# Start-up reordering: the first modulation's weight loads, the first two weight splits and the opening RMS norm on the sync, scalar and vector engines

A Trainium2 kernel in raw Bass, reviewed for correctness before it was run.

## The reference

~~~python
import jax
import jax.numpy as jnp
from jax import lax
import numpy as np
D_MODEL = 1024
BATCH = 1
SEQ = 1024
DEPTH = 2
DEC_BATCH = 1
DEC_SEQ = 32
PAST_LEN = 512
CHUNK = 64
HEAD_DIM = 64
HQ_A = 8
HKV_A = 2
G_A = HQ_A // HKV_A
WINDOW_A = 128
NPREV_A = WINDOW_A // CHUNK
H_B = 4
DH_B = 128
CONV_W = 4
H_C = 16
NPREV_C = 8
MAX_REL_C = 256
D_FF = ((8 * D_MODEL + 3 * 256 - 1) // (3 * 256)) * 256
EPS = 1e-6
NEG = -1e30
N_AB = (DEPTH + 1) // 2
N_C = DEPTH // 2
W_A = HQ_A * HEAD_DIM
KV_A = HKV_A * HEAD_DIM
W_B = H_B * DH_B
W_C = H_C * HEAD_DIM
SPLIT_AB = [W_A, W_A + KV_A, W_A + 2 * KV_A, W_A + 2 * KV_A + 2 * W_B, W_A + 2 * KV_A + 3 * W_B,
            W_A + 2 * KV_A + 3 * W_B + H_B, W_A + 2 * KV_A + 3 * W_B + 2 * H_B]
P_AB = W_A + 2 * KV_A + 3 * W_B + 2 * H_B + W_B
kernel_name = 'hybrid_streaming_encoder_step'
def rmsnorm(x, g):
    xf = x.astype(jnp.float32)
    y = xf * lax.rsqrt(jnp.mean(xf * xf, axis=-1, keepdims=True) + EPS)
    return (y * g.astype(jnp.float32)).astype(x.dtype)
def alibi_slopes():
    h = jnp.arange(1, HQ_A + 1, dtype=jnp.float32)
    return jnp.exp2(-8.0 * h / HQ_A).reshape(HKV_A, G_A)
def alibi_bias(slopes, q_pos, k_pos):
    dist = jnp.abs(q_pos[:, None] - k_pos[None, :]).astype(jnp.float32)
    return -slopes[:, :, None, None] * dist
def relpos_bias(table, q_pos, k_pos):
    rel = jnp.clip(q_pos[:, None] - k_pos[None, :], -MAX_REL_C, MAX_REL_C) + MAX_REL_C
    return table.astype(jnp.float32)[:, rel][:, None]
def attend(q, k, v, bias, valid, sinks):
    B, Lq, Hkv, G, d = q.shape
    s = jnp.einsum('bqhgd,bkhd->bhgqk', q, k).astype(jnp.float32) * (d ** -0.5) + bias
    if valid is not None:
        s = jnp.where(valid, s, NEG)
    if sinks is None:
        p = jax.nn.softmax(s, axis=-1)
    else:
        sk = sinks.astype(jnp.float32)[None, :, :, None]
        m = jnp.maximum(s.max(axis=-1), sk)
        p = jnp.exp(s - m[..., None])
        p = p / (p.sum(axis=-1, keepdims=True) + jnp.exp(sk - m)[..., None])
    o = jnp.einsum('bhgqk,bkhd->bqhgd', p.astype(v.dtype), v)
    return o.reshape(B, Lq, Hkv * G * d)
def band_attention_prompt(q, k, v, n_prev, bias_fn, sinks):
    B, S = q.shape[:2]
    nc = S // CHUNK
    pad = n_prev * CHUNK
    band = pad + CHUNK
    kp = jnp.pad(k, ((0, 0), (pad, 0), (0, 0), (0, 0)))
    vp = jnp.pad(v, ((0, 0), (pad, 0), (0, 0), (0, 0)))
    qc = jnp.moveaxis(q.reshape((B, nc, CHUNK) + q.shape[2:]), 1, 0)
    def one_chunk(args):
        c, q_c = args
        start = c * CHUNK
        k_b = lax.dynamic_slice_in_dim(kp, start, band, axis=1)
        v_b = lax.dynamic_slice_in_dim(vp, start, band, axis=1)
        q_pos = start + jnp.arange(CHUNK)
        k_pos = start - pad + jnp.arange(band)
        valid = (k_pos >= 0)[None, :]
        return attend(q_c, k_b, v_b, bias_fn(q_pos, k_pos), valid, sinks)
    out = lax.map(one_chunk, (jnp.arange(nc), qc))
    return jnp.moveaxis(out, 0, 1).reshape(B, S, -1)
def causal_conv(u, buf, w, b):
    T = u.shape[1]
    up = jnp.concatenate([buf.astype(u.dtype), u], axis=1)
    y = up[:, 0:T] * w[0]
    for j in range(1, CONV_W):
        y = y + up[:, j:j + T] * w[j]
    return jax.nn.silu(y + b), up[:, -(CONV_W - 1):]
def mlstm_chunk(state, q, k, v, logi, logf):
    C, n, m = state
    L = q.shape[2]
    b = jnp.cumsum(logf, axis=-1)
    causal = jnp.tril(jnp.ones((L, L), dtype=bool))
    logD = jnp.where(causal, b[..., :, None] - b[..., None, :] + logi[..., None, :], -jnp.inf)
    inter = b + m[..., None]
    m_t = jnp.maximum(inter, logD.max(axis=-1))
    a = jnp.exp(inter - m_t)
    w = jnp.einsum('bhtd,bhsd->bhts', q, k) * jnp.exp(logD - m_t[..., None])
    num = a[..., None] * jnp.einsum('bhvk,bhtk->bhtv', C, q) + jnp.einsum('bhts,bhsv->bhtv', w, v)
    den = a * jnp.einsum('bhk,bhtk->bht', n, q) + w.sum(axis=-1)
    h = num / jnp.maximum(jnp.abs(den), jnp.exp(-m_t))[..., None]
    bL = b[..., -1]
    logw_end = bL[..., None] - b + logi
    m_new = jnp.maximum(bL + m, logw_end.max(axis=-1))
    a_end = jnp.exp(bL + m - m_new)
    w_end = jnp.exp(logw_end - m_new[..., None])
    C_new = a_end[..., None, None] * C + jnp.einsum('bhs,bhsv,bhsk->bhvk', w_end, v, k)
    n_new = a_end[..., None] * n + jnp.einsum('bhs,bhsk->bhk', w_end, k)
    return (C_new, n_new, m_new), h
def mixer_ab(h, j, W, cache):
    B, T, _ = h.shape
    f32 = jnp.float32
    qa, ka, va, qkb, vb, ig, fg, og = jnp.split(h @ W['w_in_ab'][j], SPLIT_AB, axis=-1)
    qa = qa.reshape(B, T, HKV_A, G_A, HEAD_DIM)
    ka = ka.reshape(B, T, HKV_A, HEAD_DIM)
    va = va.reshape(B, T, HKV_A, HEAD_DIM)
    slopes = alibi_slopes()
    sinks = W['sink_a'][j].reshape(HKV_A, G_A)
    bias_fn = lambda qp, kp: alibi_bias(slopes, qp, kp)
    if cache is None:
        out_a = band_attention_prompt(qa, ka, va, NPREV_A, bias_fn, sinks)
        new_k, new_v = ka[:, -WINDOW_A:], va[:, -WINDOW_A:]
        conv_buf = jnp.zeros((B, CONV_W - 1, 2 * W_B), h.dtype)
        state = (jnp.zeros((B, H_B, DH_B, DH_B), f32), jnp.zeros((B, H_B, DH_B), f32), jnp.zeros((B, H_B), f32))
    else:
        ck, cv, s_c, s_n, s_m, conv_buf = cache
        lc = ck.shape[1]
        k_all = jnp.concatenate([ck.astype(ka.dtype), ka], axis=1)
        v_all = jnp.concatenate([cv.astype(va.dtype), va], axis=1)
        q_pos = PAST_LEN + jnp.arange(T)
        k_pos = PAST_LEN - lc + jnp.arange(lc + T)
        out_a = attend(qa, k_all, v_all, bias_fn(q_pos, k_pos), None, sinks)
        new_k, new_v = ka, va
        state = (s_c.astype(f32), s_n.astype(f32), s_m.astype(f32))
    qk_c, conv_new = causal_conv(qkb, conv_buf, W['conv_w_b'][j], W['conv_b_b'][j])
    heads = lambda a: a.reshape(B, T, H_B, DH_B).transpose(0, 2, 1, 3).astype(f32)
    qb = heads(qk_c[..., :W_B])
    kb = heads(qk_c[..., W_B:]) * (DH_B ** -0.5)
    vh = heads(vb)
    bg = W['b_gates_b'][j].astype(f32)
    logi = (ig.astype(f32) + bg[:H_B]).transpose(0, 2, 1)
    logf = jax.nn.log_sigmoid(fg.astype(f32) + bg[H_B:]).transpose(0, 2, 1)
    if cache is None:
        nc = T // CHUNK
        to_chunks = lambda a: jnp.moveaxis(a.reshape(a.shape[:2] + (nc, CHUNK) + a.shape[3:]), 2, 0)
        xs = tuple(to_chunks(a) for a in (qb, kb, vh, logi, logf))
        state, hs = lax.scan(lambda st, x_c: mlstm_chunk(st, *x_c), state, xs)
        hb = jnp.moveaxis(hs, 0, 2).reshape(B, H_B, T, DH_B)
    else:
        state, hb = mlstm_chunk(state, qb, kb, vh, logi, logf)
    hb = hb.transpose(0, 2, 1, 3)
    hb = hb * lax.rsqrt(jnp.mean(hb * hb, axis=-1, keepdims=True) + EPS) * W['hnorm_b'][j].astype(f32).reshape(H_B, DH_B)
    hb = jax.nn.sigmoid(og.astype(f32)) * hb.reshape(B, T, W_B)
    out = jnp.concatenate([out_a, hb.astype(h.dtype)], axis=-1) @ W['w_out_ab'][j]
    return out, (new_k, new_v) + state + (conv_new,)
def mixer_c(h, j, W, cache):
    B, T, _ = h.shape
    q, k, v = jnp.split(h @ W['w_in_c'][j], 3, axis=-1)
    q = q.reshape(B, T, H_C, 1, HEAD_DIM)
    k = k.reshape(B, T, H_C, HEAD_DIM)
    v = v.reshape(B, T, H_C, HEAD_DIM)
    table = W['relbias_c'][j]
    bias_fn = lambda qp, kp: relpos_bias(table, qp, kp)
    if cache is None:
        out = band_attention_prompt(q, k, v, NPREV_C, bias_fn, None)
        new_k, new_v = k[:, -NPREV_C * CHUNK:], v[:, -NPREV_C * CHUNK:]
    else:
        ck, cv = cache
        lc = ck.shape[1]
        k_all = jnp.concatenate([ck.astype(k.dtype), k], axis=1)
        v_all = jnp.concatenate([cv.astype(v.dtype), v], axis=1)
        q_pos = PAST_LEN + jnp.arange(T)
        k_pos = PAST_LEN - lc + jnp.arange(lc + T)
        out = attend(q, k_all, v_all, bias_fn(q_pos, k_pos), None, None)
        new_k, new_v = k, v
    return out @ W['w_out_c'][j], (new_k, new_v)
def swiglu(h, i, W):
    return (jax.nn.silu(h @ W['w_ffn_gate'][i]) * (h @ W['w_ffn_up'][i])) @ W['w_ffn_down'][i]
def trunk(x, c, caches, W):
    ab_states, c_states = [], []
    for i in range(DEPTH):
        mod = jax.nn.silu(c) @ W['w_ada'][i] + W['b_ada'][i]
        sh1, sc1, gt1, sh2, sc2, gt2 = [m[:, None, :] for m in jnp.split(mod, 6, axis=-1)]
        g = W['norm_g'][i]
        h = rmsnorm(x, g[0]) * (1 + sc1) + sh1
        j = i // 2
        if i % 2 == 0:
            cache = None if caches is None else tuple(a[j] for a in caches[:6])
            y, st = mixer_ab(h, j, W, cache)
            ab_states.append(st)
        else:
            cache = None if caches is None else tuple(a[j] for a in caches[6:])
            y, st = mixer_c(h, j, W, cache)
            c_states.append(st)
        x = x + gt1 * rmsnorm(y, g[1])
        h = rmsnorm(x, g[2]) * (1 + sc2) + sh2
        x = x + gt2 * rmsnorm(swiglu(h, i, W), g[3])
    stack = lambda sts: tuple(jnp.stack(s) for s in zip(*sts))
    return x, stack(ab_states) + stack(c_states)
def setup_inputs(seed: int = 0) -> dict:
    key = jax.random.key(seed)
    keys = iter(jax.random.split(key, 40))
    def nrm(shape, scale):
        return jax.random.normal(next(keys), shape, jnp.float32) * scale
    d = D_MODEL
    la = min(WINDOW_A, PAST_LEN)
    lc = min(NPREV_C * CHUNK, PAST_LEN)
    return {
        'x_prompt': nrm((BATCH, SEQ, d), 1.0),
        'x_sample': nrm((DEC_BATCH, DEC_SEQ, d), 1.0),
        'cache_a_k': nrm((N_AB, DEC_BATCH, la, HKV_A, HEAD_DIM), 1.0),
        'cache_a_v': nrm((N_AB, DEC_BATCH, la, HKV_A, HEAD_DIM), 1.0),
        'state_b_c': nrm((N_AB, DEC_BATCH, H_B, DH_B, DH_B), 0.3),
        'state_b_n': nrm((N_AB, DEC_BATCH, H_B, DH_B), 0.3),
        'state_b_m': nrm((N_AB, DEC_BATCH, H_B), 0.5),
        'state_b_conv': nrm((N_AB, DEC_BATCH, CONV_W - 1, 2 * W_B), 1.0),
        'cache_c_k': nrm((N_C, DEC_BATCH, lc, H_C, HEAD_DIM), 1.0),
        'cache_c_v': nrm((N_C, DEC_BATCH, lc, H_C, HEAD_DIM), 1.0),
        'c_prompt': nrm((BATCH, d), 1.0),
        'c_sample': nrm((DEC_BATCH, d), 1.0),
        'w_in_ab': nrm((N_AB, d, P_AB), d ** -0.5),
        'sink_a': nrm((N_AB, HQ_A), 0.5),
        'conv_w_b': nrm((N_AB, CONV_W, 2 * W_B), CONV_W ** -0.5),
        'conv_b_b': nrm((N_AB, 2 * W_B), 0.02),
        'b_gates_b': jnp.concatenate([nrm((N_AB, H_B), 0.1), 3.0 + nrm((N_AB, H_B), 0.5)], axis=-1),
        'hnorm_b': 1.0 + nrm((N_AB, W_B), 0.1),
        'w_out_ab': nrm((N_AB, W_A + W_B, d), (W_A + W_B) ** -0.5),
        'w_in_c': nrm((N_C, d, 3 * W_C), d ** -0.5),
        'relbias_c': nrm((N_C, H_C, 2 * MAX_REL_C + 1), 0.5),
        'w_out_c': nrm((N_C, W_C, d), W_C ** -0.5),
        'w_ada': nrm((DEPTH, d, 6 * d), 0.5 * d ** -0.5),
        'b_ada': nrm((DEPTH, 6 * d), 0.02),
        'norm_g': 1.0 + nrm((DEPTH, 4, d), 0.1),
        'w_ffn_gate': nrm((DEPTH, d, D_FF), d ** -0.5),
        'w_ffn_up': nrm((DEPTH, d, D_FF), d ** -0.5),
        'w_ffn_down': nrm((DEPTH, D_FF, d), D_FF ** -0.5),
    }
def reference(x_prompt, x_sample, cache_a_k, cache_a_v, state_b_c, state_b_n, state_b_m, state_b_conv,
              cache_c_k, cache_c_v, c_prompt, c_sample, w_in_ab, sink_a, conv_w_b, conv_b_b, b_gates_b,
              hnorm_b, w_out_ab, w_in_c, relbias_c, w_out_c, w_ada, b_ada, norm_g, w_ffn_gate, w_ffn_up,
              w_ffn_down):
    W = dict(w_in_ab=w_in_ab, sink_a=sink_a, conv_w_b=conv_w_b, conv_b_b=conv_b_b, b_gates_b=b_gates_b,
             hnorm_b=hnorm_b, w_out_ab=w_out_ab, w_in_c=w_in_c, relbias_c=relbias_c, w_out_c=w_out_c,
             w_ada=w_ada, b_ada=b_ada, norm_g=norm_g, w_ffn_gate=w_ffn_gate, w_ffn_up=w_ffn_up,
             w_ffn_down=w_ffn_down)
    y_prompt, sp = trunk(x_prompt, c_prompt, None, W)
    caches = (cache_a_k, cache_a_v, state_b_c, state_b_n, state_b_m, state_b_conv, cache_c_k, cache_c_v)
    y_sample, ss = trunk(x_sample, c_sample, caches, W)
    pa_k, pa_v, pb_c, pb_n, pb_m, pb_conv, pc_k, pc_v = sp
    sa_k, sa_v, sb_c, sb_n, sb_m, sb_conv, sc_k, sc_v = ss
    return (y_prompt, y_sample, pa_k, pa_v, pb_c, pb_n, pb_m, pb_conv, pc_k, pc_v,
            sa_k, sa_v, sb_c, sb_n, sb_m, sb_conv, sc_k, sc_v)
_drawn_inputs = setup_inputs
def setup_inputs(seed=0):
    import zlib
    import numpy as np
    out = dict(_drawn_inputs(seed))
    spreads = {}
    factors = {'sink_a': 8.0}
    for name, (base, spread) in spreads.items():
        noise = np.random.default_rng([zlib.crc32(name.encode()), seed]).standard_normal(out[name].shape)
        drawn = base * np.exp(spread * noise) if base else spread * noise
        out[name] = jnp.asarray(drawn.astype(out[name].dtype))
    for name, factor in factors.items():
        out[name] = (out[name] * factor).astype(out[name].dtype)
    return out
~~~

## The kernel before

This version passed the check below.

Parts that the change does not touch are left out, as marked.

~~~python
import concourse.bass as bass
from concourse import mybir
from contextlib import ExitStack
import numpy as np
F32 = mybir.dt.float32
F32R = mybir.dt.float32r
ALU = mybir.AluOpType
ACT = mybir.ActivationFunctionType
D = 1024
TP, TS = 1024, 32
T = TP + TS
KD = D // 128
NTT = 3
TW = T // NTT
NBLK = TP // 128
HQ_A, HKV_A, HD = 8, 2, 64
H_B, DH_B = 4, 128
H_C = 16
W_A = HQ_A * HD
W_B = H_B * DH_B
COL_KA, COL_VA = W_A, W_A + 128
COL_QKB = W_A + 256
COL_VB = COL_QKB + 2 * W_B
COL_IG = COL_VB + W_B
COL_FG = COL_IG + H_B
COL_OG = COL_FG + H_B
D_FF = 2816
FF_GROUPS = [5, 5, 4, 4, 4]
PREV_C = 512
MAX_REL = 256
EPS = 1e-6
BIG = 1e30
QSCALE = -(HD ** -0.5)
KSCALE = DH_B ** -0.5
REV = 768
CONV_W = 4
DMA_RING = 2048
UW = 3 + TP + 3 + TS
CW = UW - 3
BW = {"A": 256, "C": 640}
CREDIT = 3
# ... lines 42 to 62 left out
def build(nc, ins, outs):
    I, O = ins, outs
    plan, TILES = tile_plan()
    ctx = ExitStack()
    with ctx:
        def at(name, shape, offset, dt=F32):
            return nc.alloc_sbuf_tensor_at(name, shape, dt, offset=offset)
        HB_ = KD * T * 4
# ... lines 71 to 75 left out
        FFM = max(FF_GROUPS)
# ... lines 77 to 81 left out
        YF = R1 + 6 * T * 4 * 2
        y_ffn = at("y_ffn", [128, KD, T], YF)
        x = at("x", [128, KD, T], YF + HB_)
        XE = YF + 2 * HB_
# ... lines 86 to 88 left out
        SM = XE + 24576
# ... lines 90 to 119 left out
        MX = R1 + 2 * HB_
# ... lines 121 to 152 left out
        SELW = 2 * T + NBLK + 1
# ... lines 154 to 159 left out
        FB = F0 + 4256
# ... lines 161 to 169 left out
        XT = R1
# ... lines 171 to 173 left out
        ADB = KD * 256 * 4
# ... lines 175 to 177 left out
        MS = XE - 10240
# ... lines 179 to 208 left out
        psum = ctx.enter_context(nc.psum_tensor("psum", [128, 8, 512], F32))
# ... lines 210 to 213 left out
        x_spill = nc.dram_tensor("x_spill", [128, KD * T], F32, kind="Internal")
        rev_dram = nc.dram_tensor("rev_dram", [16, REV], F32, kind="Internal")
        bias_dram = nc.dram_tensor("bias_dram", [H_C, 128, 640], F32, kind="Internal")
        def sem(name):
            return ctx.enter_context(nc.semaphore(name))
        par_in, par2_in, misc_in, x_in_sem = sem("par_in"), sem("par2_in"), sem("misc_in"), sem("x_in_sem")
        const_done, rows_t, rows_got = sem("const_done"), sem("rows_t"), sem("rows_got")
        c_ready, ada_done, ada_got, derived = sem("c_ready"), sem("ada_done"), sem("ada_got"), sem("derived")
        ada_copied, ada_t = sem("ada_copied"), sem("ada_t")
        ada_loaded = [sem(f"ada_loaded{i}") for i in range(4)]
# ... lines 224 to 228 left out
        sq_done, ss_done, ms_done, rt_done = sem("sq_done"), sem("ss_done"), sem("ms_done"), sem("rt_done")
        x_new, xn_done, hh_done, hl_done = sem("x_new"), sem("xn_done"), sem("hh_done"), sem("hl_done")
        sqy_done, acc_done = sem("sqy_done"), sem("acc_done")
        spilled, x_loaded = sem("spilled"), sem("x_loaded")
# ... lines 233 to 259 left out
        PAIR = [(tt, par) for tt in range(NTT) for par in range(2)]
        def tt_cols(tt):
            return slice(tt * TW, (tt + 1) * TW)
        def groups(tt):
            if tt < NTT - 1:
# ... lines 265 to 278 left out
        KINDS = {
            "A": dict(n0=0, r0=4, o0=0, pre=0, lag=2, score_bufs=3, fill0=0, probs=probs_a),
            "C": dict(n0=72, r0=4 + 72, o0=8, pre=4, lag=1, score_bufs=2, fill0=5, probs=probs),
        }
        def one_of(i, first=0):
            return slice(first + i, first + i + 1) if isinstance(i, int) else bass.ds(i + first, 1)
        def num_bank(c):
            return 0 if c % 2 else 7
# ... lines 287 to 289 left out
        def _(sp):
            def rows_in(dst, r, src):
                n = src.shape[0]
                sp.dma_start(dst[r:r + n, :], src).then_inc(par_in if dst is prm_in else par2_in, 16)
                return r + n
            v128 = lambda a, pat: a.rearrange(pat, c=128)
            r = rows_in(prm_in, 0, v128(I["c_prompt"], "b (k c) -> (b k) c"))
            r = rows_in(prm_in, r, v128(I["c_sample"], "b (k c) -> (b k) c"))
            r = rows_in(prm_in, r, v128(I["norm_g"], "l n (k c) -> (l n k) c"))
            r = rows_in(prm_in, r, v128(I["conv_w_b"], "l j (k c) -> (l j k) c"))
            r = rows_in(prm_in, r, v128(I["conv_b_b"], "l (k c) -> (l k) c"))
            r = rows_in(prm_in, r, v128(I["hnorm_b"], "l (k c) -> (l k) c"))
            r = rows_in(prm_in, r, I["state_b_n"].rearrange("l b h c -> (l b h) c"))
            assert r == 128
            r = rows_in(prm2_in, 0, v128(I["b_ada"], "l (k c) -> (l k) c"))
            r = rows_in(prm2_in, r, v128(I["state_b_conv"], "l b j (k c) -> (l b j k) c"))
            assert r == 120
            sp.dma_start(ident[:, :], I["ident"]).then_inc(misc_in, 16)
            sp.dma_start(table[:, :], I["relbias_c"][0]).then_inc(rev_ok, 16)
            ada = I["w_ada"].rearrange("l (k p) n -> l p k n", p=128)
            xp = I["x_prompt"].rearrange("o (b p) d -> p (o b) d", p=128)
            for half in range(2):
                sp.dma_start(x_in[:, 4 * half:4 * half + 4, :], xp[:, 4 * half:4 * half + 4, :]).then_inc(x_in_sem, 16)
            sp.dma_start(x_in[0:TS, NBLK, :], I["x_sample"][0]).then_inc(x_in_sem, 16)
            def load(g, parts):
                if not (isinstance(g, int) and g < 2):
                    sp.wait_ge(lo_done, g - 1)
                for dst, src in parts:
                    sp.dma_start(dst, src).then_inc(w_loaded[parts_slot[0]], 16)
            parts_slot = [0]
            def plain(w, slot, cols, kt):
                parts_slot[0] = slot
                cut = {8: (0, 3, 6, 8), 5: (0, 2, 4, 5), 4: (0, 1, 2, 4)}[kt]
                return [(w_raw[:, slot, a:b, :], w[:, a:b, cols]) for a, b in zip(cut, cut[1:])]
            view = lambda a: a.rearrange("(k p) n -> p k n", p=128)
            w_ab = view(I["w_in_ab"][0])
            for i, c in enumerate((COL_KA, COL_VA)):
                load(i, plain(w_ab, i, slice(c, c + 128), KD))
            def ada_load(ring, layer, q, n):
                for u in range(4):
                    sp.wait_ge(ada_done, q * 4 + (n + u + 1))
                    c = bass.ds(q * 1024 + ((n + u) * 256 - layer * 6 * D), 256)
                    sp.dma_start(ring[u][:, :, :], ada[layer][:, :, c]).then_inc(ada_loaded[u], 16)
            with sp.Fori(0, 2) as q:
                ada_load(ada_s, 0, q, 0)
            sp.wait_ge(rev_built, 2)
            sp.dma_start(rev_dram.ap(), rtable[:, :]).then_inc(rev_st, 16)
            sp.wait_ge(rev_st, 16)
            sp.dma_start(bias_dram.ap(), bass.AP(rev_dram, 127, [[REV, H_C], [-1, 128], [1, 640]])).then_inc(toeplitz, 16)
            def q_tile(t):
                g = plan["qa"][0] + t
                slot = g % 2
                parts_slot[0] = slot
                c0, c1 = slice(t * HD, t * HD + HD), slice(t * HD + 256, t * HD + 256 + HD)
                load(g, [(w_raw[:, slot, :, 0:HD], w_ab[:, :, c0]),
                         (w_raw[:, slot, 0:4, HD:128], w_ab[:, 0:4, c1]),
                         (w_raw[:, slot, 4:8, HD:128], w_ab[:, 4:8, c1])])
            def gates_tile():
                g = plan["gates"][0]
                parts_slot[0] = g % 2
                load(g, [(w_raw[:, g % 2, :, 0:4], w_ab[:, :, COL_IG:COL_IG + 4]),
                         (w_raw[:, g % 2, :, 32:36], w_ab[:, :, COL_FG:COL_FG + 4]),
                         (w_raw[:, g % 2, :, 64:68], w_ab[:, :, COL_FG:COL_FG + 4])])
            def head_tile(h, i):
                g0 = plan["heads"][0]
                c = (COL_QKB, COL_QKB + W_B, COL_VB, COL_OG, COL_QKB + 128)[i]
                load(h * 4 + (g0 + i), plain(w_ab, (g0 + i) % 2, bass.ds(h * 128 + c, 128) if not isinstance(h, int)
                                             else slice(h * 128 + c, h * 128 + c + 128), KD))
            q_tile(0)
            q_tile(1)
            ada_load(ada_m, 0, 0, 8)
            q_tile(2)
            ada_load(ada_m, 0, 0, 12)
            q_tile(3)
            with sp.Fori(1, 3) as q:
                ada_load(ada_m, 0, q, 12)
            ada_load(ada_m, 1, 3, 12)
            gates_tile()
            with sp.Fori(4, 6) as q:
                ada_load(ada_m, 1, q, 12)
            head_tile(0, 0)
            with sp.Fori(6, 9) as q:
                ada_load(ada_m, 1, q, 12)
            with sp.Fori(0, H_B - 1) as hd:
                for i in range(1, 5):
                    head_tile(hd, i)
            for i in range(1, 4):
                head_tile(H_B - 1, i)
            def out_tiles(layer):
                g0 = plan[f"out{layer}"][0]
                w = view(I["w_out_c"][0]) if layer else None
                with sp.Fori(0, KD // 2) as j:
                    for par in range(2):
                        slot = (g0 + par) % 2
                        c = bass.ds(j * 256 + par * 128, 128)
                        if layer:
                            parts = plain(w, slot, c, KD)
                        else:
                            parts_slot[0] = slot
# ... lines 389 to 392 left out
                            parts = [(w_raw[0:HD, slot, 0:4, :], lo_h[:, :, c]),
                                     (w_raw[HD:128, slot, 0:4, :], hi_h[:, :, c]),
                                     (w_raw[:, slot, 4:8, :], rest[:, :, c])]
                        load(j * 2 + (g0 + par), parts)
            def ffn_tiles(layer):
                wg, wu = view(I["w_ffn_gate"][layer]), view(I["w_ffn_up"][layer])
                f0 = 0
                for n, ff in enumerate(FF_GROUPS):
                    g0 = plan[f"gu{layer}{n}"][0]
                    with sp.Fori(0, ff) as f:
                        c = bass.ds(f * 128 + f0 * 128, 128)
                        load(f * 2 + g0, plain(wg, g0 % 2, c, KD))
                        load(f * 2 + (g0 + 1), plain(wu, (g0 + 1) % 2, c, KD))
                    wd = view(I["w_ffn_down"][layer][f0 * 128:(f0 + ff) * 128, :])
                    g0 = plan[f"down{layer}{n}"][0]
                    with sp.Fori(0, KD // 2) as j:
                        for par in range(2):
                            load(j * 2 + (g0 + par), plain(wd, (g0 + par) % 2, bass.ds(j * 256 + par * 128, 128), ff))
                    f0 += ff
            out_tiles(0)
            ffn_tiles(0)
            w_c = view(I["w_in_c"][0])
            g0 = plan["qkv"][0]
            with sp.Fori(0, KD // 2) as j:
                for i in range(6):
                    c = bass.ds(j * 256 + (i // 3) * 128 + (i % 3) * D, 128)
                    load(j * 6 + (g0 + i), plain(w_c, (g0 + i) % 2, c, KD))
            out_tiles(1)
            ffn_tiles(1)
            for b in range(NBLK + 1):
                sp.wait_ge(yt_read, b + 1)
                n = qrows(b)
                dst = O["y_prompt"][0, b * 128:(b + 1) * 128, :] if b < NBLK else O["y_sample"][0]
                sp.dma_start(dst, y_out[b % 2][0:n, :]).then_inc(y_st[b % 2], 16)
            sp.wait_ge(y_st[0], 16 * (NBLK // 2 + 1))
            sp.wait_ge(y_st[1], 16 * (NBLK // 2))
        @block.gpsimd
        def _(pool):
# ... lines 431 to 447 left out
            with pool.Fori(0, 4) as t:
                for e in range(2):
                    pool.wait_ge(scores_read, t * 18 + CREDIT)
                    apart(pool)
                    pool.dma_start(neg_bias[:, e, 0:256].unsqueeze(1), I["alibi"].rearrange("h p c -> p h c")[:, bass.ds(t + e * 4, 1), :]
                                   ).then_inc(bias_raw[e], 16)
            pool.wait_ge(ol_done, one(8))
# ... lines 455 to 463 left out
            with pool.Fori(0, H_B) as h:
                for i in range(2):
                    pool.wait_ge(evac_act, h * 12 + (CREDIT + plan["heads"][2] + 3 * (i + 1)))
                    apart(pool)
                    for name, c in (("pb_conv", TP), ("sb_conv", UW - 3)):
                        dst = O[name][0, 0].rearrange("j f -> f j")
                        pool.dma_start(dst[bass.ds(h * 128 + i * W_B, 128), :], u_in[i][:, c:c + 3]).then_inc(conv_stored, 16)
                pool.wait_ge(conv_stored, h * 64 + 64)
                pool.sem_inc(conv_free, 1)
                pool.wait_ge(memT_read, one(h + 1))
                apart(pool)
                for i, (nc_, nn) in enumerate((("pb_c", "pb_n"), ("sb_c", "sb_n"))):
                    dst = O[nc_][0, 0].rearrange("h v k -> v h k")
                    pool.dma_start(dst[:, bass.ds(h, 1), :], mem_out[:, i, 0:128]).then_inc(state_st, 16)
                    dst = O[nn][0, 0].rearrange("h k -> k h")
                    pool.dma_start(dst[:, bass.ds(h, 1)], mem_out[:, i, 128:129]).then_inc(state_st, 16)
                pool.wait_ge(state_st, h * 64 + 64)
                pool.sem_inc(state_free, 1)
# ... lines 482 to 490 left out
            def bias_c(hp, e, first=False):
                if not first:
                    pool.wait_ge(scores_read, hp * 18 + (CREDIT + 72 - 18 + 9 * (e + 1)))
                    apart(pool)
                pool.dma_start(neg_bias[:, e, :].unsqueeze(1), bias_dram.ap().rearrange("h p c -> p h c")[:, bass.ds(hp * 2 + e, 1), :]).then_inc(bias_raw[e], 16)
                pool.wait_ge(bias_raw[e], hp * 16 + (64 + 16))
                apart(pool)
                nc.gpsimd.memset(neg_bias[0:64, e, 576:640], BIG)
                nc.gpsimd.memset(neg_bias[64:128, e, 0:64], BIG).then_inc(bias_ok[e], 1)
            def caches_c(hp, par):
                for name, dst, s in (("cache_c_k", cache_k, ck_in), ("cache_c_v", cache_v, cv_in)):
                    src = I[name][0, 0].rearrange("(b p) h d -> p b (h d)", p=128)
                    pool.dma_start(dst[par][:, :, :], src[:, :, bass.ds(hp * 128, 128)]).then_inc(s[par], 16)
            def stores_c(hp):
                pool.wait_ge(t_read, hp * 22 + (76 + 4))
                apart(pool)
                for pn, sn, src in (("pc_k", "sc_k", k_out), ("pc_v", "sc_v", v_tok[:, 4:9, :])):
                    dst = O[pn][0, 0].rearrange("(b p) h d -> p b (h d)", p=128)
                    pool.dma_start(dst[:, :, bass.ds(hp * 128, 128)], src[:, 0:4, :]).then_inc(kv_stored, 16)
                    dst = O[sn][0, 0].rearrange("p h d -> p (h d)")
                    pool.dma_start(dst[:, bass.ds(hp * 128, 128)], src[0:TS, 4, :]).then_inc(kv_stored, 16)
            def pair_c(hp, par, last):
                if not last:
# ... lines 514 to 532 left out
        def _(pe):
# ... lines 534 to 614 left out
            def attention(kind, it, q, k, kct, vt, vc, par, fill, pre):
                c = KINDS[kind]
                N = lambda n: it * 18 + (c["n0"] + n)
                R = lambda n: it * (18 + c["pre"]) + (c["r0"] + c["pre"] + n)
# ... lines 619 to 833 left out
            def pair(hp, par, last):
                c = KINDS["C"]
                R = lambda n: hp * 22 + (c["r0"] + n)
# ... lines 837 to 878 left out
        def _(act):
            A = nc.scalar.activation
            for s in (decay_done, kvx_done, num_read, memT_read, conv_in):
                act.sem_inc(s, 1)
            act.sem_inc(evac_act, CREDIT)
            def split_hi(g, slot):
                if not (isinstance(g, int) and g < 2):
                    act.wait_ge(proj_done, g * 3 - 3)
                act.wait_ge(w_loaded[slot], loads(g, slot))
                A(w_hi[:, slot], w_raw[:, slot], ACT.Copy).then_inc(hi_done, 1)
            def loads(g, slot):
                return (g - slot) * 24 + 48
            def split_next(g, slot):
                if isinstance(g, int) and g + 2 >= TILES:
                    return
                split_hi(g + 2, slot)
            act.wait_ge(rows_t, 1)
            A(prm[:, :], bank(0, 128), ACT.Copy).then_inc(rows_got, 1)
            act.drain()
            A(silu_c[:, :, :].rearrange("p k r -> p r k"), prm[:, 0:16].rearrange("p (r k) -> p r k", r=2), ACT.Silu).then_inc(c_ready, 1)
            act.wait_ge(rows_t, 2)
            A(prm2[:, :], bank(1, 120), ACT.Copy).then_inc(rows_got, 1)
            for k in range(KD):
                act.wait_ge(xt_done, 3 * k + 1)
                A(x[:, k, 0:512], bank(0), ACT.Copy).then_inc(xt_act, 1)
            def square(n, tt):
                if n:
                    act.wait_ge(x_new, 3 * (n // 2 - 1) + tt + 1)
                A(norm_buf[:, :, tt_cols(tt)], x[:, :, tt_cols(tt)], ACT.Square).then_inc(sq_done, 1)
            def root(n, tt):
                act.wait_ge(ms_done, 3 * n + tt + 1)
                A(rstd[:, tt], rstd[:, tt], ACT.Sqrt).then_inc(rt_done, 1)
            def h_out(n, tt):
                act.wait_ge(xn_done, 3 * n + tt + 1)
                for k in range(KD):
                    for a, b, r in groups(tt):
                        c = slice(tt * TW + a, tt * TW + b)
                        A(norm_buf[:, k, c], norm_buf[:, k, c], ACT.Identity, scale=pre_scale[:, n, k, r:r + 1], bias=mod[:, 3 * n, k, r:r + 1])
                act.drain()
                A(h_hi[:, :, tt_cols(tt)], norm_buf[:, :, tt_cols(tt)], ACT.Copy).then_inc(hh_done, 1)
            for g in range(2):
                split_hi(g, g)
            act.wait_ge(xt_dve, 16)
            act.wait_ge(xt_act, 8)
            for tt in range(NTT):
                square(0, tt)
            for tt in range(NTT):
                root(0, tt)
            act.wait_ge(derived, 1)
            for tt in range(NTT):
                h_out(0, tt)
            def copies(name, i, slot, dst, func=ACT.Copy, scale=1.0, wait=None, g=None):
                g0, _, a0, _ = plan[name]
                for tt in range(NTT):
                    act.wait_ge(proj_done, i * 3 + (3 * g0 + tt + 1))
                    A(dst(tt), bank(tt, TW), func, scale=scale).then_inc(evac_act, 1)
                split_next(i + g0, slot)
            def attention(kind, it, sinks, fill, pre):
                c = KINDS[kind]
                N = lambda n: it * 18 + (c["n0"] + n)
                TD = lambda n: it * (20 + c["pre"]) + ((0 if kind == "A" else 4 + 80) + (4 if kind == "A" else 0) + c["pre"] + n)
                lag, sb, probs, f0 = c["lag"], c["score_bufs"], c["probs"], c["fill0"]
                pre()
                def exps(n):
                    p = n % 9
                    m, (w, _) = qrows(p), score_width(kind, p)
                    act.wait_ge(scores_read, N(n) + (CREDIT + 1))
                    if sinks:
                        e = n // 9
                        A(sink_e[0:m, n % 6:n % 6 + 1], sink2[0:m, e:e + 1], ACT.Exp, scale=-1.0, bias=mins[0:m, n % 6:n % 6 + 1])
                    A(probs[0:m, n % sb, 0:w], probs[0:m, n % sb, 0:w], ACT.Exp, scale=-1.0,
                      bias=mins[0:m, n % 6:n % 6 + 1], accum_out=sums[0:m, n % 6:n % 6 + 1]).then_inc(p_done, 1)
                def copy(n):
                    p = n % 9
                    m, kb = qrows(p), key_blocks(kind, p)
                    act.wait_ge(t_done, TD(n) + 1)
                    full = sum(kn == 128 for _, kn in kb)
                    if full == len(kb):
                        A(probs_t[:, n % 2, 0:full, 0:m], tps[:, 0:full, 0:m], ACT.Copy).then_inc(t_read, 1)
                    else:
                        A(probs_t[:, n % 2, 0:full, 0:m], tps[:, 0:full, 0:m], ACT.Copy)
                        A(probs_t[0:TS, n % 2, full, 0:m], tps[0:TS, full, 0:m], ACT.Copy).then_inc(t_read, 1)
# ... lines 961 to 969 left out
                for r in range(2):
# ... lines 971 to 973 left out
                    nb, c0 = (5, 0) if r == 0 else (4, 640)
                    dst = o_hi[:, bass.ds(it, 1) if not isinstance(it, int) else slice(it, it + 1), :]
                    w = 640 if r == 0 else T - 640
                    A(dst[:, :, c0:c0 + w], psum_cols(w), ACT.Copy).then_inc(oh_done, 1)
            def psum_cols(w):
                return psum[:, 5:7, :].rearrange("p b c -> p (b c)")[:, 0:w].unsqueeze(1)
            act.wait_ge(spilled, 16)
            act.wait_ge(rev_st, 16)
# ... lines 982 to 1056 left out
            def head(hd):
# ... lines 1058 to 1072 left out
                act.wait_ge(og_done, one(hd + 1))
                A(o_hi[:, one_of(hd, 4), :], ot_f[:, 0:T].unsqueeze(1), ACT.Copy).then_inc(oh9, 1)
            head(0)
            with act.Fori(1, H_B) as hd:
# ... lines 1077 to 1095 left out
            def ffn(layer):
                for n, ff in enumerate(FF_GROUPS):
                    g0, _, a0, d0 = plan[f"gu{layer}{n}"]
                    nff = 3 * (sum(FF_GROUPS) * layer + sum(FF_GROUPS[:n]))
                    if n == 0:
# ... lines 1101 to 1106 left out
                        for i in range(2):
                            split_hi(g0 + 2 + i, (g0 + i) % 2)
                    with act.Fori(1 if n == 0 else 0, ff) as f:
                        for tt in range(NTT):
                            act.wait_ge(proj_done, f * 6 + (3 * g0 + tt + 1))
                            act.wait_ge(evac_dve, f * 3 + (d0 + CREDIT))
                            A(sil[:, tt_cols(tt)], bank(tt, TW), ACT.Silu).then_inc(evac_act, 1)
                        split_hi(f * 2 + (g0 + 2), g0 % 2)
                        for tt in range(NTT):
                            act.wait_ge(evac_dve, f * 3 + (d0 + CREDIT + tt + 1))
                            A(ff_hi[:, bass.ds(f, 1), tt_cols(tt)].rearrange("p o c -> p (o c)"), ffs[:, tt_cols(tt)], ACT.Copy
                              ).then_inc(ffhi_done, 1)
                        split_hi(f * 2 + (g0 + 3), (g0 + 1) % 2)
                    g0 = plan[f"down{layer}{n}"][0]
                    final = n == len(FF_GROUPS) - 1
                    def step(tile, tt, i, u):
                        act.wait_ge(evac_dve, u + (d0_ + CREDIT + 1))
                        act.wait_ge(acc_done, u + (24 + 48 * layer + 1))
                        src = y_ffn[:, bass.ds(tile, 1) if not isinstance(tile, int) else slice(tile, tile + 1), tt_cols(tt)]
                        A(sq_ring[i][:, :], src.rearrange("p o c -> p (o c)"), ACT.Square).then_inc(sqy_done, 1)
                    d0_ = plan[f"down{layer}{n}"][3]
                    with act.Fori(0, KD // 2 - final) as j:
                        for par in range(2):
                            if final:
                                for tt in range(NTT):
                                    step(j * 2 + par, tt, tt, j * 6 + (3 * par + tt))
                            split_hi(j * 2 + (g0 + par + 2), (g0 + par) % 2)
                    if final:
                        for s_, (tt, par) in enumerate(PAIR):
                            step(KD - 2 + par, tt, s_ % 3, 3 * (KD - 2) + s_)
                        if layer == 0:
                            for par in range(2):
                                split_hi(g0 + KD + par, (g0 + par) % 2)
            def residual(n, h_next):
                if h_next is None:
# ... lines 1142 to 1149 left out
                if n == 1:
                    act.wait_ge(derived, 2)
                h_out(h_next, 0)
                square(n + 1, 2)
# ... lines 1154 to 1162 left out
            def qkv_step(hp, par, f, b):
# ... lines 1164 to 1166 left out
                if tt == NTT - 1:
                    split_hi(hp * 3 + (g0 + i + 2), (g0 + 3 * par + i) % 2)
            for s_, (tt, i) in enumerate(PAIR):
                act.wait_ge(proj_done, 3 * g0 + s_ + 1)
                A((q_c, k_c)[i][0][:, tt_cols(tt)], bank(s_ % 3, TW), ACT.Copy, scale=QSCALE if i == 0 else 1.0).then_inc(evac_act, 1)
            for i in range(2):
                split_hi(g0 + i + 2, (g0 + i) % 2)
            for f in range(6, 9):
                qkv_step(0, 0, f, f % 3)
            act.wait_ge(spilled, 64)
            def pair(hp, par, last):
                TD = lambda n: hp * 24 + (84 + n)
# ... lines 1179 to 1207 left out
                act.wait_ge(yt_done, b + 1)
                if b >= 2:
                    act.wait_ge(y_st[b % 2], 16 * (b // 2))
                A(y_out[b % 2][0:m, :], psum[0:m, 2 * (b % 2):2 * (b % 2) + 2, :].rearrange("p b c -> p (b c)"), ACT.Copy).then_inc(yt_read, 1)
        @block.vector
        def _(dve):
            V = nc.vector
            for s in (ada_got, ol_done, w_done, og_done, ol9, conv_done, o_read):
                dve.sem_inc(s, 1)
            dve.sem_inc(ada_copied, 2)
            dve.sem_inc(acc_done, CREDIT)
            dve.sem_inc(evac_dve, CREDIT)
            dve.sem_inc(scores_read, CREDIT)
            def split_lo(g, slot):
                dve.wait_ge(hi_done, g + 1)
                V.tensor_tensor(w_lo[:, slot], w_raw[:, slot], w_hi[:, slot].bitcast(F32), ALU.subtract).then_inc(lo_done, 1)
            def split_next(g, slot):
                if isinstance(g, int) and g + 2 >= TILES:
                    return
                split_lo(g + 2, slot)
            dve.wait_ge(sink_ok, 16)
            V.tensor_scalar(neg_sink[:, :], neg_sink[:, :], -1.0, None, ALU.mult).then_inc(sink_neg, 1)
            dve.wait_ge(rev_ok, 16)
            pad = BW["C"] - 1 - MAX_REL
            V.tensor_scalar(rtable[:, 0:pad], table[:, 2 * MAX_REL:2 * MAX_REL + 1].to_broadcast([16, pad]), -1.0, None,
                            ALU.mult).then_inc(rev_built, 1)
            V.tensor_scalar(rtable[:, pad:REV], table[:, 2 * MAX_REL:2 * MAX_REL - (REV - pad):-1], -1.0, None,
                            ALU.mult).then_inc(rev_built, 1)
            for k in range(KD):
                for part in (1, 2):
                    dve.wait_ge(xt_done, 3 * k + part + 1)
                    n = 512 if part == 1 else TS
                    V.tensor_copy(x[:, k, 512 * part:512 * part + n], bank(part, n)).then_inc(xt_dve, 1)
            for g in range(2):
                split_lo(g, g)
            def ada_copy(q, m, b_):
                dve.wait_ge(ada_done, q * 4 + (4 + m + 1))
                V.tensor_copy(ada_row[:, m % 4, :], psum[0:2, b_, 0:256]).then_inc(ada_copied, 1)
            def ada_group(q, b_):
                dve.wait_ge(ada_t, q + 1)
                V.tensor_tensor(mod[:, bass.ds(q, 1)].rearrange("p o k r -> p (o k) r"),
                                psum[:, b_, 0:16].rearrange("p (k r) -> p k r", r=2),
                                prm2[:, bass.ds(q * 8, 8)].unsqueeze(2).to_broadcast([128, KD, 2]),
                                ALU.add).then_inc(ada_got, 1)
            def derive(s):
                gb = lambda n: prm[:, 16 + 8 * n:24 + 8 * n].unsqueeze(2).to_broadcast([128, KD, 2])
                return (lambda: V.scalar_tensor_tensor(pre_scale[:, s], mod[:, 3 * s + 1], 1.0, gb(2 * s), ALU.add, ALU.mult),
                        lambda: V.tensor_tensor(post_gate[:, s], mod[:, 3 * s + 2], gb(2 * s + 1), ALU.mult))
            def mean_square(n, tt, b0=4):
                dve.wait_ge(ss_done, 3 * n + tt + 1)
                V.tensor_scalar(rstd[:, tt], bank(b0 + tt, TW), 1.0 / D, EPS, ALU.mult, ALU.add).then_inc(ms_done, 1)
            def rms(n, tt, src):
                dve.wait_ge(rt_done, 3 * n + tt + 1)
                V.reciprocal(rstd[:, tt], rstd[:, tt])
                dve.drain()
                return V.tensor_tensor(norm_buf[:, :, tt_cols(tt)], src[:, :, tt_cols(tt)],
                                       rstd[:, tt].unsqueeze(1).to_broadcast([128, KD, TW]), ALU.mult)
            def h_low(i, tt):
                dve.wait_ge(hh_done, 3 * i + tt + 1)
                V.tensor_tensor(h_lo[:, :, tt_cols(tt)], norm_buf[:, :, tt_cols(tt)], h_hi[:, :, tt_cols(tt)].bitcast(F32),
                                ALU.subtract).then_inc(hl_done, 1)
            def first_modulation():
                with dve.Fori(0, 2) as q:
                    for u in range(4):
                        ada_copy(q, u, 3 + u % 2)
                    ada_group(q, 5)
                dve.drain()
                derive(0)[0]().then_inc(derived, 1)
            for tt in range(NTT):
                mean_square(0, tt, 0)
            for tt in range(NTT):
                rms(0, tt, x).then_inc(xn_done, 1)
            first_modulation()
            for tt in range(NTT):
                h_low(0, tt)
            def add_square(u, wait, i, tt):
                dve.wait_ge(*wait)
                V.tensor_tensor(sq_sum[:, tt_cols(tt)], sq_sum[:, tt_cols(tt)], sq_ring[i][:, :], ALU.add).then_inc(acc_done, 1)
            def residual(n, src, more):
                def add(tt, first=True):
                    if first:
                        mean_square(n, tt)
                    rms(n, tt, src)
                    dve.drain()
                    for k in range(KD):
                        for a, b, r in groups(tt):
                            c = slice(tt * TW + a, tt * TW + b)
                            last = V.scalar_tensor_tensor(x[:, k, c], norm_buf[:, k, c], post_gate[:, n // 2, k, r:r + 1],
                                                          x[:, k, c], ALU.mult, ALU.add)
                    last.then_inc(x_new, 1)
                i = (n + 1) // 2
                add(0)
                add(1)
                if not more:
                    add(2)
                    return
                mean_square(n + 1, 0)
                mean_square(n, 2)
                rms(n + 1, 0, x).then_inc(xn_done, 1)
                add(2, False)
                mean_square(n + 1, 1)
                h_low(i, 0)
                rms(n + 1, 1, x).then_inc(xn_done, 1)
                mean_square(n + 1, 2)
                h_low(i, 1)
                rms(n + 1, 2, x).then_inc(xn_done, 1)
                h_low(i, 2)
            def attention(kind, it, sinks, fill):
                c = KINDS[kind]
                N = lambda n: it * 18 + (c["n0"] + n)
                lag, sb, probs = c["lag"], c["score_bufs"], c["probs"]
                f0 = c["fill0"]
                for i in range(20 + lag):
                    if i >= lag + 2:
                        n = i - lag - 2
                        e, p = n // 9, n % 9
                        m = qrows(p)
                        s6 = slice(n % 6, n % 6 + 1)
                        dve.wait_ge(o_done, N(n) + 1)
                        src = sums
# ... lines 1328 to 1356 left out
                for r in range(2):
                    dve.wait_ge(oh_done, it * 2 + (c["o0"] + r + 1))
                    c0, w = (0, 640) if r == 0 else (640, T - 640)
                    sel = bass.ds(it, 1) if not isinstance(it, int) else slice(it, it + 1)
                    src = psum[:, 5:7, :].rearrange("p b c -> p (b c)")[:, 0:w].unsqueeze(1)
                    V.tensor_tensor(o_lo[:, sel, c0:c0 + w], src, o_hi[:, sel, c0:c0 + w].bitcast(F32), ALU.subtract
                                    ).then_inc(ol_done, 1)
# ... lines 1364 to 1368 left out
            with dve.Fori(0, 2) as j:
                for par in range(2):
                    t = j * 2 + par
                    V.tensor_copy(sink2[:, :].unsqueeze(2), neg_sink[:, :].rearrange("p (e t) -> p e t", e=2)[:, :, bass.ds(t, 1)])
                    split_lo(t + (plan["qa"][0] + 2), (plan["qa"][0] + par) % 2)
                    dve.drain()
                    def fill(i):
                        v = 20 * par + i
                        if i < 20 and v % 2 == 1:
                            ada_copy(j * 5, 8 + v // 2, 0)
                        if i <= 20 and v in (8, 16, 24, 32) or v == 40:
                            ada_group(j * 5 + (2 + v // 8 - 1), 4)
                    attention("A", t, True, fill)
            dve.drain()
            for s in range(4):
                if s:
                    derive(s)[0]()
                last = derive(s)[1]()
            last.then_inc(derived, 1)
            V.memset(h_tok[:, :, :], 0.0)
            V.memset(ssq[:, :], 0.0)
# ... lines 1390 to 1413 left out
            for dst, src, per in ((brd[:, T:2 * T], brd[:, 0:T], m_prev), (row["wend"][:, :], row["g"][:, :], nm_end)):
                V.tensor_tensor(dst[:, 0:TP].rearrange("p (b c) -> p b c", c=128), src[:, 0:TP].rearrange("p (b c) -> p b c", c=128),
                                per[:, 0:NBLK].unsqueeze(2).to_broadcast([4, NBLK, 128]), ALU.add)
                last = V.tensor_scalar(dst[:, TP:T], src[:, TP:T], per[:, NBLK:NBLK + 1], None, ALU.add)
            last.then_inc(gate_rows, 1)
# ... lines 1419 to 1430 left out
            def head_state(hd):
# ... lines 1432 to 1434 left out
                V.tensor_copy(mem[1][:, 0:128].unsqueeze(1), mem_in[:, hs, :])
                V.tensor_copy(mem[1][:, 128:129], prm[:, one_of(hd, 124)]).then_inc(mem_done, 1)
                dve.drain()
                V.tensor_scalar(nm_h[:, :], brd[:, 0:T], onehot[:, :], None, ALU.mult)
# ... lines 1439 to 1633 left out
_OUTS = [
# ... lines 1635 to 1648 left out
def kernel(**inputs):
# ... lines 1650 to 1653 left out
    for name, a in {**inputs, **constants()}.items():
        a = np.ascontiguousarray(a)
        arrays[f"in_{name}"] = a
        ins[name] = nc.dram_tensor(f"in_{name}", a.shape, mybir.dt.from_np(a.dtype), kind="ExternalInput").ap()
    for name, shape in _OUTS:
        outs[name] = nc.dram_tensor(f"out_{name}", shape, F32, kind="ExternalOutput").ap()
# ... lines 1660 to 1663 left out
~~~

## The change

The change aims to shorten the start of the kernel. The four `w_ada` tiles of modulation group 0 are fetched before the first two projection weights. The hi/lo splits of those weights leave the head of the scalar and vector queues, so the squares and roots start earlier. The vector engine interleaves the evacuation of modulation groups 0 and 1 with the normalisation of the three column blocks, and publishes `derived` before the third block so that the scalar engine can begin `h_out` sooner.

~~~diff
--- before.py
+++ after.py
@@ -322,17 +322,17 @@
                 cut = {8: (0, 3, 6, 8), 5: (0, 2, 4, 5), 4: (0, 1, 2, 4)}[kt]
                 return [(w_raw[:, slot, a:b, :], w[:, a:b, cols]) for a, b in zip(cut, cut[1:])]
             view = lambda a: a.rearrange("(k p) n -> p k n", p=128)
             w_ab = view(I["w_in_ab"][0])
-            for i, c in enumerate((COL_KA, COL_VA)):
-                load(i, plain(w_ab, i, slice(c, c + 128), KD))
             def ada_load(ring, layer, q, n):
                 for u in range(4):
                     sp.wait_ge(ada_done, q * 4 + (n + u + 1))
                     c = bass.ds(q * 1024 + ((n + u) * 256 - layer * 6 * D), 256)
                     sp.dma_start(ring[u][:, :, :], ada[layer][:, :, c]).then_inc(ada_loaded[u], 16)
-            with sp.Fori(0, 2) as q:
-                ada_load(ada_s, 0, q, 0)
+            ada_load(ada_s, 0, 0, 0)
+            for i, c in enumerate((COL_KA, COL_VA)):
+                load(i, plain(w_ab, i, slice(c, c + 128), KD))
+            ada_load(ada_s, 0, 1, 0)
             sp.wait_ge(rev_built, 2)
             sp.dma_start(rev_dram.ap(), rtable[:, :]).then_inc(rev_st, 16)
             sp.wait_ge(rev_st, 16)
             sp.dma_start(bias_dram.ap(), bass.AP(rev_dram, 127, [[REV, H_C], [-1, 128], [1, 640]])).then_inc(toeplitz, 16)
@@ -915,16 +915,16 @@
                         c = slice(tt * TW + a, tt * TW + b)
                         A(norm_buf[:, k, c], norm_buf[:, k, c], ACT.Identity, scale=pre_scale[:, n, k, r:r + 1], bias=mod[:, 3 * n, k, r:r + 1])
                 act.drain()
                 A(h_hi[:, :, tt_cols(tt)], norm_buf[:, :, tt_cols(tt)], ACT.Copy).then_inc(hh_done, 1)
-            for g in range(2):
-                split_hi(g, g)
             act.wait_ge(xt_dve, 16)
             act.wait_ge(xt_act, 8)
             for tt in range(NTT):
                 square(0, tt)
             for tt in range(NTT):
                 root(0, tt)
+            for g in range(2):
+                split_hi(g, g)
             act.wait_ge(derived, 1)
             for tt in range(NTT):
                 h_out(0, tt)
             def copies(name, i, slot, dst, func=ACT.Copy, scale=1.0, wait=None, g=None):
@@ -1237,18 +1237,16 @@
                 for part in (1, 2):
                     dve.wait_ge(xt_done, 3 * k + part + 1)
                     n = 512 if part == 1 else TS
                     V.tensor_copy(x[:, k, 512 * part:512 * part + n], bank(part, n)).then_inc(xt_dve, 1)
-            for g in range(2):
-                split_lo(g, g)
             def ada_copy(q, m, b_):
                 dve.wait_ge(ada_done, q * 4 + (4 + m + 1))
                 V.tensor_copy(ada_row[:, m % 4, :], psum[0:2, b_, 0:256]).then_inc(ada_copied, 1)
             def ada_group(q, b_):
                 dve.wait_ge(ada_t, q + 1)
-                V.tensor_tensor(mod[:, bass.ds(q, 1)].rearrange("p o k r -> p (o k) r"),
+                V.tensor_tensor(mod[:, one_of(q)].rearrange("p o k r -> p (o k) r"),
                                 psum[:, b_, 0:16].rearrange("p (k r) -> p k r", r=2),
-                                prm2[:, bass.ds(q * 8, 8)].unsqueeze(2).to_broadcast([128, KD, 2]),
+                                prm2[:, slice(8 * q, 8 * q + 8) if isinstance(q, int) else bass.ds(q * 8, 8)].unsqueeze(2).to_broadcast([128, KD, 2]),
                                 ALU.add).then_inc(ada_got, 1)
             def derive(s):
                 gb = lambda n: prm[:, 16 + 8 * n:24 + 8 * n].unsqueeze(2).to_broadcast([128, KD, 2])
                 return (lambda: V.scalar_tensor_tensor(pre_scale[:, s], mod[:, 3 * s + 1], 1.0, gb(2 * s), ALU.add, ALU.mult),
@@ -1265,20 +1263,23 @@
             def h_low(i, tt):
                 dve.wait_ge(hh_done, 3 * i + tt + 1)
                 V.tensor_tensor(h_lo[:, :, tt_cols(tt)], norm_buf[:, :, tt_cols(tt)], h_hi[:, :, tt_cols(tt)].bitcast(F32),
                                 ALU.subtract).then_inc(hl_done, 1)
-            def first_modulation():
-                with dve.Fori(0, 2) as q:
-                    for u in range(4):
-                        ada_copy(q, u, 3 + u % 2)
-                    ada_group(q, 5)
-                dve.drain()
-                derive(0)[0]().then_inc(derived, 1)
             for tt in range(NTT):
                 mean_square(0, tt, 0)
-            for tt in range(NTT):
+            for m in range(4):
+                ada_copy(0, m, 3 + m % 2)
+            ada_group(0, 5)
+            for tt in range(2):
                 rms(0, tt, x).then_inc(xn_done, 1)
-            first_modulation()
+                for m in range(4 + 2 * tt, 6 + 2 * tt):
+                    ada_copy(0, m, 3 + m % 2)
+            ada_group(1, 5)
+            dve.drain()
+            derive(0)[0]().then_inc(derived, 1)
+            rms(0, 2, x).then_inc(xn_done, 1)
+            for g in range(2):
+                split_lo(g, g)
             for tt in range(NTT):
                 h_low(0, tt)
             def add_square(u, wait, i, tt):
                 dve.wait_ge(*wait)
~~~

## The check

The check is the build for the chip, then a run in the instruction-level simulator with its race detector on. The run must end, and the outputs must be finite and agree with the reference within bounds. The ways it can end:

A. it passes
B. a data race: two accesses to the same memory (SBUF, PSUM or DRAM) that nothing orders, a PSUM bank conflict among them
C. a semaphore race: a wait that different increments can meet, or an increment or clear that is not ordered with a wait and can change what the wait sees
D. deadlock or hang: instructions wait on each other for ever, whether the build finds the cycle, the simulator stops, or the run times out
E. NaN or inf turns up in an output or on the way
F. wrong values: finite, but they differ from the reference by more than the check allows
G. a read of memory that was never written or still holds another tile's data, or an access out of bounds
H. the build refuses the kernel: no space, an operand or instruction that the hardware rules do not allow, or a check of the builder such as low-precision accumulation
I. the chip stops the program with an error

## The review, before the run

The PE and Pool start-up code and part of the SBUF layout are not shown. The argument therefore compares the order of events before and after.

**Deadlock between Act and DVE.** Both halves of the split moved.
- Act now runs `square` x3, `root` x3, `split_hi` x2, then `act.wait_ge(derived, 1)`.
- DVE runs `mean_square` x3, modulation and `rms` 0 and 1, `derive`, `rms` 2, then `split_lo` x2.
- `root` needs `ms_done`, which now comes before any DVE wait on `hi_done`. `split_lo` needs `hi_done`, which Act raises before it waits on `derived`.
- Moving only one of the two could have closed a cycle. Together they do not.

**SP.** `ada_load(ada_s, 0, 0, 0)` waits for `ada_done` 1 to 4. The consumer's `4 + m + 1` shows that `ada_done` starts with a credit of 4. Even if PE granted that credit only after the x transposes, `x_in` is issued earlier and nothing before `split_hi` needs a weight. Group 1 waits for 5 to 8, as trip q=1 did. `load` for g<2 waits on nothing, and three DMAs of 16 make the 48 in `loads`. `q_tile(0)` and `q_tile(1)` wait for `lo_done` 1 and 2, which now arrive later but need nothing further from SP.

**Modulation counts.** `ada_copy(0, m, 3 + m % 2)` for m=0..7 waits for 5..12, on banks 3,4,3,4,…, exactly as `q*4 + (4+u+1)` did. The ranges 4–5 and 6–7 cover the second group. `ada_group(0, 5)` still precedes the m=4 copy, so its `ada_t` wait protects slot 0 of `ada_row`. Bank 5 and `ada_got` keep their order. PE sees the same sequence of `ada_copied` and `ada_got`, with `mean_square` still first, so its order remains feasible.

**Same-engine hazards.** `derive(0)[0]` reads `mod[:, 1]`, and the `dve.drain()` after `ada_group(1, 5)` stands between them. The Trainium skill's "VectorE: DVE Perf Modes" says a dependent pair on that engine needs such ordering. `rms` keeps its own drain after the reciprocal. `rms` reads x copies that DVE itself wrote; those are ordered through `xt_dve`, Act's squares and roots, and `rt_done`.

**`derived` before `rms(0, 2)`.** This is the real weakening.
- Act's `h_out` separately waits for `xn_done, 3 * n + tt + 1`, so block 2 is not read early.
- `h_out(0, 0)` may write columns 0–351 of `norm_buf` while `rms(0, 2)` writes 704–1055. The columns are disjoint, and `residual` already overlaps these operations the same way.
- Act's later writes over spilled x follow `h_out(0, 2)`, hence `xn_done` 3.

**Buffers whose ordering moved.** `w_raw` is refilled only after `lo_done`, and `split_lo` still precedes `h_low`. The `ada_m` loads follow `lo_done` 2, which now also implies all three `rms`, so that order is not weaker. The group 0 `ada_s` loads were already unordered against the norm. `norm_buf` squares are overwritten only after `ss_done` and `mean_square`.

**PSUM.** `mean_square` reads banks 0–2, the copies 3–4 and the group 5. No producer moved to another bank. The skill's "PSUM — Partial Sum Buffer" makes bank sharing the hazard, and the sharing is unchanged.

**Build and shapes.** `one_of(0)` gives `slice(0, 1)`, and the rearrange still merges a dimension of size 1. The `prm2` slice is 8 wide and broadcasts to `[128, 8, 2]`. `bass.ds` with an integer start was already used by `ada_load(ada_m, 0, 0, 8)`. Register callers of `ada_group` still take the dynamic branch.

**Numerics.** Every operation has the same operands, so the values should be identical.

**Least trusted place.** The early `derived` and early `ada_row` writes. A hidden Pool wait that used `derived` to mean "x has been read", or an `ada_row` overlapping `rstd`, would have been legal before and would race now. Nothing shown suggests either.

Chances: A 0.87, B 0.04, C 0.01, D 0.04, E 0.005, F 0.015, G 0.01, H 0.01, I 0.00.

Forecast: A

## The result

The version passed the check.

## Which parts matter

Each of these was run through the same check:

- the change without its part at lines 326 to 327 (from `for i, c in enumerate((COL_KA, COL_VA)):`) of the kernel before: failed with a data race ("RaceCondition: Single-core race (core 0) / WRITE(w_raw_59) without proper synchronization with prior op WRITE(w_raw_59) that updates w_loaded0 to 16, but this WRITE only waited on w_loaded0 >= 0. Both are SDMA packets (numbered per (queue, engine) ring, over the whole run, in the order their producers registered them): prior is packets on HWDGE queue of SP (qSPDynamicHW) engines 0,1,2,3,4,5,6,7,8,9,10,11,12,13,14,15 (#14 on engine 0); current is packets on HWDGE queue of SP (qSPDynamicHW) engines 0,1,2,3,4,5,6,7,8,9,10,11,12,13,14,15 (#24 on engine 0): s")
- the change without its part at lines 333 to 334 (from `with sp.Fori(0, 2) as q:`) of the kernel before: deadlocked ("DeadlockException: Deadlock detected! / simulate(): machine quiescent with 14 timeline(s) still parked — deadlock: /   core 0 I-11623: parked on SemWait { wait: SyncWait { sync_type: semaphore, id: 120, ant_name: Some("w_loaded0"), wait_mode: sem_ge_imm, wait_value: Some(48), wait_reg: None }, receive_overhead_ns: 8 }")
- the change without its part at lines 1248 to 1280 (from `V.tensor_tensor(mod[:, bass.ds(q, 1)].rearrange("p o k r -> p (o k) r"`) of the kernel before: deadlocked ("DeadlockException: Deadlock detected! / simulate(): machine quiescent with 48 timeline(s) still parked — deadlock: /   core 0 I-11652: parked on SemWait { wait: SyncWait { sync_type: semaphore, id: 124, ant_name: Some("proj_done"), wait_mode: sem_ge_imm, wait_value: Some(1), wait_reg: None }, receive_overhead_ns: 8 }")

## Why

The version passed, and in each of the three runs with a part left out one half of a move was missing and the run failed.

**The first two weight loads.** `load` has no wait for tiles 0 and 1: `if not (isinstance(g, int) and g < 2)`. A second such issue to a slot is not ordered with the first.
- With the old loop kept beside the new one, tile 0 was written twice. The detector reported the second write as having "only waited on w_loaded0 >= 0".
- The ring numbers fit if each DMA takes one number on engine 0. Fourteen DMAs come first (seven parameter rows, two more, `ident`, `table`, three of x), so #14 is the first piece of tile 0. Six weight pieces and four `ada` tiles bring the count to #24, its repeat.
- With the old `Fori` kept and the new lines missing, nothing loaded the tiles. Act's `split_hi(0, 0)`, placed after the roots, parks on `w_loaded0` at (0-0)*24+48 = 48. DVE's `split_lo(0, 0)`, at its new place, then waits for `hi_done` 1. SP's next weight load, `q_tile(0)`, stands later in SP's stream and waits for `lo_done`. Act therefore waits for a load that SP holds back for DVE, and DVE waits for Act.

**The low split.** Without the part at lines 1248 to 1280, the removal at the head of the DVE stream stands and the new `split_lo(g, g)` does not exist. `lo_done` never counts tiles 0 and 1. The run parked on `proj_done` 1. That wait follows the `h_out` calls on Act, and its increment, by the name, comes from PE's first projection. That PE holds this projection for `lo_done` fits the result, but PE's lines are not printed.

**Order between Act and DVE.** Act runs squares, roots, both `split_hi`, then `act.wait_ge(derived, 1)`. DVE runs `mean_square` three times, the modulation with `rms` 0 and 1, `derive`, `rms` 2, then both `split_lo`. Roots need `ms_done`, which DVE gives before it waits for `hi_done`. Moving Act's split alone would leave DVE in `split_lo` ahead of `mean_square`, waiting for `hi_done`, while Act sits in `root` ahead of `split_hi`, waiting for `ms_done`. That is a cycle (not run).

**`derived` before the third norm.** `derived` no longer implies that all three blocks are normalised. `act.wait_ge(xn_done, 3 * n + tt + 1)` guards each block, so `h_out(0, 2)` waits for `xn_done` 3. Had `h_out` relied on `derived` alone, it could have read the third block before DVE wrote it (not run).

**Modulation counts.** Eight calls of `ada_copy(0, m, 3 + m % 2)` wait for 5 to 12 and alternate banks 3 and 4, as the loop over q did. `ada_group(0, 5)` still comes before m = 4, which reuses slot 0 of `ada_row`. `dve.drain()` still separates the last group from `derive(0)[0]()`.

**Not settled.** Act's part and the removal at the head of DVE were not left out separately. The `one_of(q)` rewrite was tested only inside the larger part, so no run isolates it. No run reports a time.

## On a chip

The pass rests on the simulator's model of order and values, and nothing shown measures whether the start is faster on a chip. The Trainium skill's "ScalarE: Activation LUTs" says that the square root is a table fit with a loose error budget, so the norms deserve a comparison on hardware; nothing shown says how the simulator evaluates it.

## The review in hindsight

The forecast was right. The deciding step was the trace of Act against DVE: "Moving only one of the two could have closed a cycle. Together they do not." It rests on `mean_square` standing before any DVE wait on `hi_done`, and on Act raising `hi_done` before it waits for `derived`. The other good step was to find that `xn_done` covers what `derived` no longer promises.

One step was thin. "PE sees the same sequence of `ada_copied` and `ada_got`" leaves out that `lo_done` 1 and 2 now come after the modulation, where they used to come first. A PE stream that waited for `lo_done` ahead of its modulation matmuls would have run before the change and hung after it. The printed code narrows this: a projection needs `h_hi`, which needs `derived`, so no projection could finish before the modulation of groups 0 and 1 in either version. Where PE's wait on `lo_done` stands is in lines not printed, and the passing run settles it.

The review noted that "`load` for g<2 waits on nothing" and that SP's counts still came out, but did not add that a leftover copy of the loop would therefore race. The first run with a part left out showed exactly that.

## What to carry to other kernels

When a producer and its consumer sit on different engines and both are moved, list each engine's waits in order and check that neither half now stands behind something the other must give first. A moved block must appear exactly once: a leftover copy of an unguarded load can race with the moved one, and a lost copy can starve the waits that count on its increments. When a signal is raised earlier than before, check that its waiters have another wait for whatever it used to imply.
